# A change to a kernel

A Trainium2 kernel in raw Bass. Each change is traced through the code before it is run; then its result is given, and at the end why.

## The inputs

From the reference program:

~~~python
D_MODEL = 1024
BATCH = 1
SEQ = 256
DEPTH = 2
N_MIXERS = 2
N_MLSTM = (DEPTH + 1) // 2
N_HGRN = DEPTH // 2
CHUNK = 64
M_HEADS = 8
M_DV = D_MODEL // M_HEADS
M_DQK = M_DV // 2
M_QK = M_HEADS * M_DQK
M_V = M_HEADS * M_DV
M_PROJ = 2 * M_QK + 2 * M_V + 2 * M_HEADS
CONV_K = 4
IGATE_CAP = 15.0
HG_EXPAND = 128
HG_HEADS = D_MODEL // HG_EXPAND
HG_DK = HG_EXPAND
HG_DV = D_MODEL // HG_HEADS
HG_PROJ = 2 * HG_HEADS * HG_DK + 2 * D_MODEL
D_FF = 2816
N_EXPERTS = 8
TOP_K = 2
D_FF_EXPERT = D_FF // 2
EPS = 1e-6
NEG = -1e30
F_FLOOR = 1e-30
DEPTH_2 = 1
MEM_LEN = 256
MOBA_HEADS = 8
MOBA_HEAD_DIM = 64
MOBA_BLOCK = 256
MOBA_TOPK = 3
FOX_HEADS = 8
FOX_HEAD_DIM = 64
MEM_HEADS = 4
MEM_HEAD_DIM = 128
Q_BLOCK = 128
ROPE_THETA = 500000.0
ROPE_FRACTION_DIV = 4
N_BRANCHES = 3
D_FF_2 = ((-((-8 * D_MODEL) // 3)) + 255) // 256 * 256
NORM_EPS = 1e-6
MOBA_WIDTH = MOBA_HEADS * MOBA_HEAD_DIM
FOX_WIDTH = FOX_HEADS * FOX_HEAD_DIM
MEM_WIDTH = MEM_HEADS * MEM_HEAD_DIM
def setup_inputs(seed=0):
    out = dict(first_inputs(seed))
    for name, value in second_inputs(seed + 1).items():
        if name != "x":
            out[name + "_2"] = value
    return out
def setup_inputs(seed=0):
    import zlib
    import numpy as np
    out = dict(_drawn_inputs(seed))
    spreads = {}
    factors = {'norm1_w': 3.685,
     'norm2_w': 2.859,
     'm_i_bias': 8.0,
     'm_conv_b': 8.0,
     'm_norm_w': 6.537,
     'h_norm_w': 4.588,
     'g_q_moba_2': 4.199,
     'g_k_moba_2': 5.651,
     'g_q_fox_2': 4.697,
     'g_k_fox_2': 4.615,
     'g_q_mem_2': 8.0,
     'g_k_mem_2': 8.0,
     'g_mem_2': 5.847,
     'b_forget_2': 32.272}
    for name, (base, spread) in spreads.items():
        noise = np.random.default_rng([zlib.crc32(name.encode()), seed]).standard_normal(out[name].shape)
        drawn = base * np.exp(spread * noise) if base else spread * noise
        out[name] = jnp.asarray(drawn.astype(out[name].dtype))
    for name, factor in factors.items():
        out[name] = (out[name] * factor).astype(out[name].dtype)
    return out
~~~

## The kernel

This version passes the check below. Parts that the changes do not touch are left out, as marked.

~~~python
from contextlib import ExitStack
import numpy as np
import concourse.bass as bass
from concourse import mybir
SEQ, D = 256, 1024
KT = D // 128
TT = SEQ // 128
M_HEADS, M_DQK, M_DV = 8, 64, 128
M_QK, M_V = M_HEADS * M_DQK, M_HEADS * M_DV
H_HEADS, H_D = 8, 128
D_FF, N_EXPERTS = 2816, 8
D_GROUP = D_FF // 2
# ... lines 13 to 24 left out
C_ID, C_CAUSAL, C_CAUSALT, C_COS, C_SIN, C_FOX, C_RANK, C_LEVEL = 0, 128, 256, 384, 400, 416, 434, 448
# ... lines 26 to 32 left out
PAIR_HEADS = 2 + 2 + 1 + 2 + 2 + 1 + 2 + 1
PAIR_FFN = PAIR_HEADS + 2 + 1 + 2 + 2
PAIR_LEVELS = PAIR_FFN + 16 + 2 + 2
# ... lines 36 to 62 left out
FEATURE_TPS = (2, 4, 6, 8, 10, 12, 20, 22)
QK_TPS = FEATURE_TPS[-2] - 7
FEATURE_PAIRS = (3, PAIR_HEADS + 1, PAIR_FFN - 1, PAIR_LEVELS - 1,
# ... lines 66 to 95 left out
def shape_constants():
# ... lines 97 to 102 left out
    half = rot // 2
    inv = (1.0 / (np.float32(500000.0) ** (np.arange(half, dtype=np.float32) * np.float32(2.0) / np.float32(rot))))
    ang = np.arange(SEQ, dtype=np.float32)[:, None] * inv.astype(np.float32)[None, :]
    for i in range(TT):
        c[:, C_COS + half * i:C_COS + half * (i + 1)] = np.cos(ang[128 * i:128 * (i + 1)])
        c[:, C_SIN + half * i:C_SIN + half * (i + 1)] = np.sin(ang[128 * i:128 * (i + 1)])
# ... lines 109 to 121 left out
def build(nc, t, out):
# ... lines 123 to 125 left out
    with ctx:
# ... lines 127 to 129 left out
        def sem(name):
            return ctx.enter_context(nc.semaphore(name))
# ... lines 132 to 135 left out
        AH = sb("AH", [128, KT, SEQ], fr)
        AL = sb("AL", [128, KT, SEQ], fr)
# ... lines 138 to 153 left out
        with ExitStack() as plain:
            AF = plain.enter_context(nc.sbuf_tensor("AF", [128, KT, SEQ], fp))
            TS = plain.enter_context(nc.sbuf_tensor("TS", [128, TT, D], fp))
# ... lines 157 to 162 left out
        ps = ctx.enter_context(nc.psum_tensor("ps", [128, 8, 512], fp))
# ... lines 164 to 185 left out
        w_used = sem("w_used")
        ada_used = sem("ada_used")
        ada_sum, gate_in, late_gate = sem("ada_sum"), sem("gate_in"), sem("late_gate")
        ps_free = sem("ps_free")
        silu_done, hid_done = sem("silu_done"), sem("hid_done")
        rows_in, small_in, cst_in, x_in, late_in = (sem("rows_in"), sem("small_in"), sem("cst_in"), sem("x_in"),
                                                    sem("late_in"))
        vec_step, act_step = sem("vec_step"), sem("act_step")
        c_in, c_tp, late_small = sem("c_in"), sem("c_tp"), sem("late_small")
        cleared, ones_set, consts_set = sem("cleared"), sem("ones_set"), sem("consts_set")
        rows_t, vec_set, cond_set = sem("rows_t"), sem("vec_set"), sem("cond_set")
        x_ready, x_part, tile_used, f_high = sem("x_ready"), sem("x_part"), sem("tile_used"), sem("f_high")
        sq_done = sem("sq_done")
        ts_ready, tp_done, a_ready = sem("ts_ready"), sem("tp_done"), sem("a_ready")
        small_mm = sem("small_mm")
        g_vec, g_act = sem("g_vec"), sem("g_act")
        conv_done, ogs_set, qk_silu = sem("conv_done"), sem("ogs_set"), sem("qk_silu")
        v_set = sem("v_set")
        col_tp, cols_set = sem("col_tp"), sem("cols_set")
        m_sc, m_exp, m_pt, m_o, heads_done = (sem("m_sc"), sem("m_exp"), sem("m_pt"), sem("m_o"), sem("heads_done"))
        h_act, h_vec, f_set, u_free = sem("h_act"), sem("h_vec"), sem("f_set"), sem("u_free")
        l_kq, l_mm, l_free = sem("l_kq"), sem("l_mm"), [sem("l_free0"), sem("l_free1")]
        n_ts, n_high, h_ready = sem("n_ts"), sem("n_high"), sem("h_ready")
        mem_in, sum_clear, fox_w_set = sem("mem_in"), sem("sum_clear"), sem("fox_w_set")
        half_set, hn_half, mod_set = sem("half_set"), sem("hn_half"), sem("mod_set")
        head_out = sem("head_out")
        at_clear = sem("at_clear")
        tokens_set, crowd_set = sem("tokens_set"), sem("crowd_set")
        pick_set, place_tp, place_set = sem("pick_set"), sem("place_tp"), sem("place_set")
        e_gather, e_high, e_in = sem("e_gather"), sem("e_high"), sem("e_in")
        e_silu, e_prod, e_tp, e_hidden = sem("e_silu"), sem("e_prod"), sem("e_tp"), sem("e_hidden")
        e_set, e_low, e_back = sem("e_set"), sem("e_low"), sem("e_back")
        e_hh, t_split, t_back = sem("e_hh"), sem("t_split"), sem("t_back")
        fcum_set, qk_ready, qk_set = sem("fcum_set"), sem("qk_ready"), sem("qk_set")
        fox_set = sem("fox_set")
# ... lines 221 to 226 stand in the diff
            return ap.rearrange("p (i n) -> p i n", i=TT)
        qk = Z[:, 0:2048].rearrange("p (k t) -> p k t", k=KT)
        vx = Z[:, 2048:2048 + TT * M_HEADS * 129].rearrange("p (i h e) -> p i h e", i=TT, h=M_HEADS)
        og = tok(Z[:, 4352:6400])
        em = Z[:, 6400:7168].rearrange("p (b n) -> p b n", b=2)
        pt = Z[:, 7168:7936].rearrange("p (b n) -> p b n", b=2)
        rows = Z[0:8, 7936:7936 + 8 * SEQ].rearrange("p (r t) -> p r t", r=8)
        high_row = Z[64:72, 7936 + 6 * SEQ:7936 + 7 * SEQ]
        hv = tok(Z[:, 2048:4096])
        at = Z[:, 6400:8448].rearrange("p (g n) -> p g n", g=16)
        ax = Z[:, 8448:9472].rearrange("p (h n) -> p h n", h=H_HEADS)
        flatA = AF[:, :, :].rearrange("p k t -> p (k t)")
        flatT = TS[:, :, :].rearrange("p i n -> p (i n)")
        hq, hk, hb = acc[:, 0, :], acc[:, 1, :], acc[:, 2, :]
        def h_decay(j, c):
            if j == 0:
                return flatA[:, 1024 * c:1024 * c + 1024]
            n = 1024 >> j
            base = 2048 - (4096 >> j)
            return hb[:, base + c * n:base + (c + 1) * n]
        Y = tok(Z[:, 0:2048])
        sil = Z[:, 2048:3072].rearrange("p (b n) -> p b n", b=2)
        hid = Z[:, 3072:4096].rearrange("p (b n) -> p b n", b=2)
        fwb = GB[:, 0, :]
        late_sums = Z[:, 0:2048]
        e_hid = acc[:, 1, :].rearrange("p (b j n) -> p b j n", b=2, j=TT)
        e_out_h, e_out_l = tok(z_back[:, 0:2048]), tok(z_back[:, 2048:4096])
        chosen, place = tok(z_back[:, 4096:4608]), tok(z_back[:, 4608:5120])
        numbers = Z[:, 4096:4352]
        upto = Z[:, 4352:4480]
        raw_at = [raw[:, i, :] for i in range(N_RAW)] + [acc[:, 0, :], acc[:, 2, :], Z[:, 2048:4096]]
        qkv = Z[:, 0:7168].rearrange("p (j i n) -> p j i n", j=7, i=TT)
        mkv = Z[:, 7168:9216].rearrange("p (j i n) -> p j i n", j=2, i=TT)
        prb = Z[:, 9216:10240].rearrange("p (b n) -> p b n", b=2)
        pts = GB[:, 0, :].rearrange("p (b n) -> p b n", b=2)
# ... lines 262 to 280 left out
        class Walk:
# ... lines 282 to 296 left out
            def next_pair(self):
                p, b = self.pair, self.pb
                self.pair, self.pb = p + 1, (b + 1) % 4
                return p, 2 * b
# ... lines 301 to 313 left out
        LEAD = 2
# ... lines 315 to 319 left out
        def _(sp):
# ... lines 321 to 367 left out
            def half(w, names, e, side=lambda j: None):
# ... lines 369 to 392 left out
            for e in range(2):
                half(w, ("ffn_w_gate", "ffn_w_up", "ffn_w_down"), e, lambda j: ffn_ada(e, j))
# ... lines 395 to 423 left out
            with sp.Fori(0, 2) as e:
                half(w.after_groups(e), ("w_gate_2", "w_up_2", "w_down_2"), e)
# ... lines 426 to 440 left out
        def _(act):
            steps = [0]
            def link(ins):
                steps[0] += 1
                ins.then_inc(act_step, 1)
                act.wait_ge(act_step, steps[0])
            act.dma_start(cst[:, C_ID:C_ID + 128], t["shape_consts"][:, C_ID:C_ID + 128]).then_inc(cst_in, 16)
            act.dma_start(TS[V_C:V_C + 8, 1, 0:128], t["c"].rearrange("a b -> (a b)").rearrange("(r p) -> r p", p=128))\
               .then_inc(c_in, 16)
            act.dma_start(X[:, :, :], t["x"][0].rearrange("(i p) n -> p i n", p=128)).then_inc(x_in, 16)
            for name, r0, n in (("norm1_w", V_NORM1, 16), ("norm2_w", V_NORM2, 16),
                                ("m_conv_w", V_CONVW, 32), ("m_conv_b", V_CONVB, 8), ("m_norm_w", V_MNORM, 8),
                                ("h_lb_logits", V_LB, 8), ("h_norm_w", V_HNORM, 8), ("g_mix_2", V_GMIX, 8),
                                ("g_mem_2", V_GMEM, 8), ("g_ffn_2", V_GFFN, 8)):
                flat = "a b c -> (a b c)" if len(t[name].shape) == 3 else "a b -> (a b)"
                act.dma_start(TS[r0:r0 + n, 1, 0:128],
                              t[name].rearrange(flat).rearrange("(r p) -> r p", p=128)).then_inc(rows_in, 16)
            act.dma_start(TS[0:96, 1, 128:256],
                          t["ada_b"].rearrange("l n -> (l n)").rearrange("(r p) -> r p", p=128)).then_inc(rows_in, 16)
            act.wait_ge(c_tp, 1)
            act.activation(cond[:, :], ps[:, 3, 0:8], ACT.Silu).then_inc(cond_set, 1)
            def hi(w, n=UNIT):
                s, full = w.next_raw()
                u, h = w.next_unit()
                act.wait_ge(raw_full[s], full)
                at_least(act, w_used, u - N_HL + 1)
                act.activation(whi[:, h, 0:n], raw_at[s][:, 0:n], ACT.Copy).then_inc(w_hi, 1)
            def his(w, k):
                for _ in range(k):
                    hi(w)
            def skip_raw(w, n):
                for _ in range(n):
                    w.next_raw()
            roots = [0]
            def root(n, c0=0):
                roots[0] += 1
                act.wait_ge(root_in, roots[0])
                act.activation(rs[:, c0:c0 + n], rs[:, c0:c0 + n], ACT.Sqrt).then_inc(root_out, 1)
            halves_set = [0]
# ... lines 480 to 485 stand in the diff
                    src = ps[:, bank + k // 2, SEQ * (k % 2):SEQ * (k % 2) + SEQ]
                    if shift is None:
                        ins = act.activation(AF[:, 4 + k, :], src, ACT.Identity, scale=scale[:, 4 + k:5 + k])
                    else:
                        ins = act.activation(AF[:, 4 + k, :], src, ACT.Identity, bias=shift[:, 4 + k:5 + k],
                                             scale=scale[:, 4 + k:5 + k])
                if split:
                    link(ins)
                    ins = act.activation(AH[:, 4:8, :], AF[:, 4:8, :], ACT.Copy)
                ins.then_inc(half_set, 1)
            def features_high(scale, qs=(0, 1)):
                n = halves_set[0]
                halves_set[0] += qs[-1]
                for q in qs:
                    act.wait_ge(tp_done, FEATURE_TPS[n] - 1 + q)
                    bank = 2 * ((FEATURE_PAIRS[n] - 1 + q) % 4)
                    for k in range(4):
                        kk = 4 * q + k
                        act.activation(AH[:, kk, :], ps[:, bank + k // 2, SEQ * (k % 2):SEQ * (k % 2) + SEQ], ACT.Identity,
                                       scale=scale if isinstance(scale, float) else scale[:, kk:kk + 1]).then_inc(f_high, 1)
            def squares(src):
                for i in range(TT):
                    act.activation(AF[:, 4 * i:4 * i + 4, :].rearrange("p k t -> p (k t)"), src[:, i, :], ACT.Square,
                                   accum_out=ss[:, i:i + 1]).then_inc(sq_done, 1)
                root(2)
            def first_squares(n):
                act.activation(idle_col, idle_col, ACT.Sqrt)
                act.wait_ge(x_part, 3 * n + 1)
                for i in range(TT):
                    act.activation(flatA[:, 512 * i:512 * i + 512], X[:, i, 0:512], ACT.Square, accum_out=ss[:, i:i + 1])\
                       .then_inc(sq_done, 1)
            def second_squares(n):
                for i in range(TT):
                    act.wait_ge(x_part, 3 * n + 2 + i)
# ... lines 520 to 522 left out
            def group(w, side=lambda j: None, begin=0):
# ... lines 524 to 535 left out
                for _ in range(8):
                    w.next_pair()
# ... lines 538 to 548 left out
            def memory_high(bank, q):
                for k in range(4):
                    kk = 4 * q + k
                    ins = act.activation(AH[:, kk, :], ps[:, bank + k // 2, SEQ * (k % 2):SEQ * (k % 2) + SEQ], ACT.Identity,
                                         scale=vec[:, V_GMEM + kk:V_GMEM + kk + 1])
                ins.then_inc(e_high, 1)
            def expert_input(v, n, tiles, qs=(0, 1), last=False):
                for q in qs:
                    act.wait_ge(e_gather, n + q + 1)
                    _, bank = v.next_pair()
# ... lines 559 to 561 left out
                    act.activation(AH[:, 4 * q:4 * q + 4, 0:128 * tiles], features_of(bank, 4, tiles), ACT.Copy)\
                       .then_inc(e_high, 1)
            def expert(v, e, tiles, last=False):
                first = v.unit - LEAD
                banks = [2 * ((v.pb + i) % 4) for i in range(E_PAIRS)]
                def silu(c):
                    act.wait_ge(w_used, first + 4 * c + 2)
# ... lines 569 to 571 left out
                def output(c):
                    act.wait_ge(w_used, first + 12 + 3 * (c + 1))
# ... lines 574 to 605 left out
            def two_experts(v, e, last=False):
                first = v.unit - LEAD
                banks = [2 * ((v.pb + i) % 4) for i in range(E_PAIRS_2)]
                def silu(x, c):
                    act.wait_ge(w_used, first + 18 * x + 4 * c + 2)
                    n, bank = E_COLS[c][1], banks[E_GU[x][c]]
                    act.activation(e_hid[:, c % 2, x, 0:n], ps[:, bank, 0:n], ACT.Silu).then_inc(e_silu, 1)
                def output(x, c):
                    act.wait_ge(w_used, first + 18 * x + 12 + 3 * (c + 1))
# ... lines 615 to 621 left out
                def next_input(q):
# ... lines 623 to 626 left out
                    act.activation(AH[:, 4 * q:4 * q + 4, :], features_of(banks[E_GATHER[q]], 4, TT), ACT.Copy)\
# ... lines 628 to 681 left out
            act.activation(rows[:, 0, :], rows[:, 0, :], ACT.Tanh, bias=bias8[0:8, 2:3], scale=1.0 / 15.0)
            link(act.activation(rows[:, 3, :], rows[:, 2, :], ACT.Exp, scale=-1.0))
            act.activation(rows[:, 3, :], rows[:, 3, :], ACT.Ln, bias=1.0).then_inc(g_act, 1)
            take(M_BEFORE[5:7])
            act.wait_ge(g_vec, 2)
            act.activation(rows[:, 7, :], rows[:, 7, :], ACT.Exp, scale=-1.0).then_inc(g_act, 1)
# ... lines 688 to 692 left out
            def values_out(c):
# ... lines 694 to 700 left out
                act.sem_inc(ps_free, 1)
# ... lines 702 to 704 left out
            def output_gate(c):
                act.wait_ge(w_used, 10 + 2 * c)
                act.activation(og[:, :, 512 * c:512 * c + 512], ps[:, 6:8, :], ACT.Tanh, scale=0.5).then_inc(ogs_set, 1)
                act.wait_ge(ogs_set, c + 1)
                act.sem_inc(ps_free, 1)
# ... lines 710 to 719 left out
            for slot in range(M_HEADS + 1):
                if slot in (3, 7):
                    output_gate(slot // 4)
                if slot < M_HEADS:
# ... lines 724 to 727 left out
                    act.activation(em[:, h % 2, 0:256], ps[:, bank, 0:256], ACT.Exp, bias=gcol[:, 0, h:h + 1], scale=-1.0)
                    act.activation(em[:, h % 2, 256:384], ps[:, bank, 256:384], ACT.Exp, bias=gcol[:, 1, h:h + 1],
                                   scale=-1.0).then_inc(m_exp, 1)
# ... lines 731 to 769 left out
            w.next_pair(), w.next_pair()
# ... lines 771 to 790 left out
            def forget_out(c):
# ... lines 792 to 796 left out
                act.activation(hk[:, cut].rearrange("p (b n) -> p b n", b=2), src, ACT.Sigmoid, scale=-1.0).then_inc(u_free, 1)
                act.wait_ge(u_free, 2 * c + 1)
                act.wait_ge(h_vec, 2)
                for k in range(4 * c, 4 * c + 4):
                    one = slice(SEQ * k, SEQ * k + SEQ)
                    ins = act.activation(flatA[:, one], flatA[:, one], ACT.Identity, bias=lbc[:, k:k + 1],
                                         scale=lbc[:, 8 + k:9 + k])
                ins.then_inc(f_set, 1)
                for k in range(4 * c, 4 * c + 4):
                    one = slice(SEQ * k, SEQ * k + SEQ)
                    act.activation(hk[:, one], hk[:, one], ACT.Identity, scale=lbc[:, 8 + k:9 + k])
# ... lines 808 to 841 left out
            def normed_high(c):
# ... lines 843 to 845 left out
                for k in range(4):
                    kk = 4 * c + k
                    act.activation(HH[:, kk, :], ps[:, bank + k // 2, SEQ * (k % 2):SEQ * (k % 2) + SEQ], ACT.Identity,
                                   scale=vec[:, V_HNORM + kk:V_HNORM + kk + 1]).then_inc(n_high, 1)
# ... lines 850 to 894 left out
            second_half(scl, mod[:, 2, :], split=False)
# ... lines 896 to 922 left out
            def memory_out(c):
# ... lines 924 to 926 left out
                act.sem_inc(ps_free, 1)
# ... lines 928 to 948 left out
            def block_out(j):
# ... lines 950 to 952 left out
                act.sem_inc(ps_free, 1)
            def transposed_out(n):
                b, which = NORMED[n][3:5]
                act.wait_ge(tp_done, QK_TPS + n)
# ... lines 957 to 960 left out
                act.sem_inc(ps_free, 1)
# ... lines 962 to 966 left out
            def fox_rows():
                act.wait_ge(fcum_set, 1)
                for h in range(A_HEADS):
                    ins = act.activation(fox_l[:, h, :], fcum, ACT.Identity, bias=cst[:, C_FOX + 10 + h:C_FOX + 11 + h],
                                         scale=cst[:, C_FOX + 2 + h:C_FOX + 3 + h])
                ins.then_inc(fox_set, 1)
            for j in range(7):
                hi(w)
                if j == 1:
                    act.wait_ge(g_vec, 4)
                    link(act.activation(frow[:, 2, :], frow[:, 1, :], ACT.Exp, scale=-1.0))
                    act.activation(frow[:, 2, :], frow[:, 2, :], ACT.Ln, bias=1.0).then_inc(g_act, 1)
# ... lines 979 to 989 left out
            def exponential(gh):
# ... lines 991 to 995 left out
                for k, (c0, n) in enumerate(((0, n0), (n0, 256))):
                    ins = act.activation(prb[:, gh % 2, c0:c0 + n], ps[:, bank, c0:c0 + n], ACT.Exp,
                                         bias=nmx[:, 2 * (gh % 2) + k:2 * (gh % 2) + k + 1], scale=dh ** -0.5,
                                         accum_out=rsum[:, 2 * (gh % 2) + k:2 * (gh % 2) + k + 1])
                ins.then_inc(t_exp, 1)
            def gate(u):
                _, b, c, _ = ATT_UNITS[u]
                act.wait_ge(w_used, first_unit + u + 1)
                act.activation(gate_at[b][c], ps[:, att_bank(u):att_bank(u) + 2, :], ACT.Tanh, scale=0.5)\
                   .then_inc(g_tanh, 1)
                act.wait_ge(g_tanh, 2 * b + c + 1)
                act.sem_inc(ps_free, 1)
# ... lines 1008 to 1010 left out
                    exponential(2 * slot)
                    exponential(2 * slot + 1)
                his(w, len(units) - 1)
                if ATT_UNITS[units[-1]][3] == 4:
                    gate(units[-1])
            his(w, len(ATT_UNITS) - ATT_INSIDE)
            features_high(0.5)
            his(w, 3)
            first_squares(3)
            hi(w)
            second_squares(3)
            features_high(vec[:, V_GFFN:V_GFFN + 8])
            w.pair, w.pb = PAIR_FFN2, PAIR_FFN2 % 4
            group(w, begin=LEAD)
            his(w, LEAD)
            group(w, begin=LEAD)
        @block.tensor
        def _(pe):
            w = Walk()
            stage = [0]
            def pair(w):
                p, bank = w.next_pair()
                at_least(pe, ps_free, p - 3)
                return bank
            def three(o, sh, sl, mh, ml, first, last):
                pe.matmul(o, sh, mh, start=first, stop=False)
                pe.matmul(o, sh, ml, start=False, stop=False)
                return pe.matmul(o, sl, mh, start=False, stop=last)
            inputs, halves_in = [0], [0]
            def input_half(q):
                if halves_in[0] < 2 * inputs[0] and q == halves_in[0] % 2:
                    halves_in[0] += 1
                    pe.wait_ge(a_ready, halves_in[0])
            def t_unit(w, bank, n=256, between=lambda: None):
                u, h = w.next_unit()
# ... lines 1046 to 1059 stand in the diff
                u, h = w.next_unit()
                if sh is AH:
                    input_half(k0 // 4)
                pe.wait_ge(w_lo, u + 1)
                wh = whi[:, h, 0:nk * n].rearrange("p (k n) -> p k n", k=nk)
                wl = wlo[:, h, 0:nk * n].rearrange("p (k n) -> p k n", k=nk)
                for i in range(tiles):
                    for k in range(nk):
                        kk = k0 + k
                        cut = slice(128 * (t0 + i), 128 * (t0 + i + 1))
                        ins = three(ps[:, bank + i, 0:n], sh[:, s0 + kk, cut], sl[:, s0 + kk, cut], wh[:, k, :], wl[:, k, :],
                                    kk == 0, kk == kts - 1)
                    if i == 0:
                        between()
                        if by_tile:
                            ins.then_inc(tile_used, 1)
                ins.then_inc(w_used, 1)
            def m_matrix(w, chunks, by_tile=False):
                for c in range(chunks):
                    bank = pair(w)
                    for k0 in (0, 4):
                        m_unit(w, bank, k0, 4, KT, by_tile=by_tile and c == chunks - 1 and k0 == 4)
            def keep_busy(w, n, bank=None):
                if bank is None:
                    at_least(pe, ps_free, w.pair - 3)
                    bank = 2 * w.pb
                for _ in range(n):
                    pe.matmul(ps[:, bank, 0:SEQ], ident, ones[:, :], start=True, stop=True)
            def transposes(w, before=0):
                stage[0] += 1
                keep_busy(w, before)
                for q in range(2):
                    pe.wait_ge(ts_ready, 2 * stage[0] - 1 + q)
                    bank = pair(w)
                    for k in range(4):
# ... lines 1095 to 1097 left out
                    ins.then_inc(tp_done, 1)
            def new_input(whole=False):
                inputs[0] += 1
                if whole:
                    halves_in[0] = 2 * inputs[0]
                    pe.wait_ge(a_ready, halves_in[0])
# ... lines 1104 to 1113 left out
            def group(w, between=lambda: None):
# ... lines 1115 to 1119 left out
                between()
# ... lines 1121 to 1144 left out
            def expert(w, e, tiles, last=False):
# ... lines 1146 to 1159 left out
                for c, (_, n) in enumerate(E_COLS):
                    for first in (True, False):
                        bank = pair(w)
                        for k0 in (0, 4):
                            if c == 0 and first:
# ... lines 1165 to 1199 left out
            def two_experts(w, e, last=False):
# ... lines 1201 to 1219 left out
                for x in range(2):
                    if x:
                        late = pair(w)
                        w.next_pair()
                    for c, (_, n) in enumerate(E_COLS):
# ... lines 1225 to 1232 left out
                        if c == 1:
                            hidden_tp(pair(w), x, 0)
                            w.next_pair()
# ... lines 1236 to 1262 left out
                if last:
                    pe.sem_inc(ps_free, N_EXPERTS * E_PAIRS - N_EXPERTS // 2 * E_PAIRS_2)
# ... lines 1265 to 1330 left out
            def m_gate_half(n):
                c, k0, i = n // 4, 4 * (n // 2 % 2), n % 2
                if i == 0:
                    if k0 == 0:
                        p, _ = w.next_pair()
                        if c:
                            pe.wait_ge(ps_free, p)
# ... lines 1338 to 1341 left out
                wh = whi[:, h_, :].rearrange("p (k n) -> p k n", k=4)
                wl = wlo[:, h_, :].rearrange("p (k n) -> p k n", k=4)
                for k in range(4):
                    kk = k0 + k
                    ins = three(ps[:, 6 + i, :], AH[:, kk, 128 * i:128 * (i + 1)], AL[:, kk, 128 * i:128 * (i + 1)],
                                wh[:, k, :], wl[:, k, :], kk == 0, kk == KT - 1)
# ... lines 1348 to 1353 left out
            for slot in range(M_HEADS + 1):
# ... lines 1355 to 1360 left out
                if slot == M_HEADS - 1:
                    p, _ = w.next_pair()
                    pe.wait_ge(ps_free, p)
# ... lines 1364 to 1372 left out
            def normed_half(q):
# ... lines 1374 to 1378 left out
                ins.then_inc(tp_done, 1)
# ... lines 1380 to 1479 left out
            for u in range(16):
                j = u // 2
                if u % 2 == 0:
                    pe.wait_ge(ps_free, PAIR_LEVELS - 3 + min(j, 1))
                    at_least(pe, u_free, j - 1)
                if u < 8:
                    t_unit(w, h_unit_bank(j) + u % 2, between=lambda: h_steps(u, 0))
                else:
                    m_unit(w, h_unit_bank(j), 4 * (u % 2), 4, KT, between=lambda: h_steps(u, 0))
                if u == 0:
                    pe.wait_ge(ps_free, PAIR_LEVELS)
# ... lines 1491 to 1548 left out
            def mixed_transposes(q):
# ... lines 1550 to 1555 left out
                ins.then_inc(tp_done, 1)
            m_unit(w, bank, 4, 4, KT, between=lambda: mixed_transposes(0))
# ... lines 1558 to 1560 left out
            def qk_transposes(n):
# ... lines 1562 to 1568 left out
                ins.then_inc(tp_done, 1)
            assert w.pair == PAIR_QKV
            for j in range(7):
# ... lines 1572 to 1576 left out
                if j == 0:
                    bank = pair(w)
                    pe.wait_ge(fox_w_set, 1)
                    for k in range(KT):
                        ins = three(ps[0:40, bank, 0:SEQ], fox_w_high[:, k, :], fox_w_low[:, k, :], AH[:, k, :], AL[:, k, :],
# ... lines 1582 to 1586 left out
            pe.wait_ge(ps_free, w.pair)
# ... lines 1588 to 1645 left out
            def stream_half(u, i):
                kind, b, c, k0 = ATT_UNITS[u]
                if i == 0:
                    if kind == "b":
                        pe.wait_ge(t_y, 4 * b + 4)
                    if k0 == 0:
                        p, _ = w.next_pair()
                        pe.wait_ge(ps_free, p if u < ATT_INSIDE else p - 2)
                    n, unit_at[u] = w.next_unit()
                    pe.wait_ge(w_lo, n + 1)
                wh = whi[:, unit_at[u], :].rearrange("p (k n) -> p k n", k=4)
                wl = wlo[:, unit_at[u], :].rearrange("p (k n) -> p k n", k=4)
                sh, sl, s0, kts = (AH, AL, k0, KT) if kind == "g" else (HH, HL, 4 * b, 4)
                for k in range(4):
                    ins = three(ps[:, att_bank(u) + i, :], sh[:, s0 + k, 128 * i:128 * (i + 1)],
                                sl[:, s0 + k, 128 * i:128 * (i + 1)], wh[:, k, :], wl[:, k, :],
# ... lines 1662 to 1685 left out
            pe.wait_ge(ps_free, w.pair)
            keep_busy(w, 3)
            pe.wait_ge(ts_ready, 2 * 8)
            for q in range(2):
# ... lines 1690 to 1694 left out
                ins.then_inc(tp_done, 1)
# ... lines 1696 to 1706 left out
        def _(dve):
            steps = [0]
            def link_count(n):
                dve.sem_inc(vec_step, n)
            def link(ins):
                steps[0] = steps[0] + 1
                ins.then_inc(vec_step, 1)
                dve.wait_ge(vec_step, steps[0])
# ... lines 1715 to 1717 left out
            def free(w, ins):
                w.next_pair()
                ins.then_inc(ps_free, 1)
                dve.wait_ge(ps_free, w.pair)
# ... lines 1722 to 1754 left out
            def root(n, width, c0=0, first=None, whole=True):
                m, y, s = ms[:, c0:c0 + n], rs[:, c0:c0 + n], nt[:, c0:c0 + n]
                if first is None:
                    link(dve.tensor_scalar(m, ss[:, c0:c0 + n], 1.0 / width, EPS, ALU.mult, ALU.add))
                else:
                    link(dve.scalar_tensor_tensor(m, ss[:, 2:4], 1.0 / width, first, ALU.mult, ALU.add))
                dve.reciprocal(y, m).then_inc(root_in, 1)
                counts["root"] += 1
                dve.wait_ge(root_out, counts["root"])
# ... lines 1764 to 1768 left out
            counts = dict(half=0, set=0, high=0, root=0, sq=0, ts=0, tp=0, a=0)
            def row_scales(by_parts, whole=True):
                counts["sq"] += 2
                dve.wait_ge(sq_done, counts["sq"])
                if by_parts:
                    first = nt[:, 2:4]
                    link(dve.tensor_scalar(first, ss[:, 0:2], 1.0 / D, EPS, ALU.mult, ALU.add))
                    counts["sq"] += 2
                    dve.wait_ge(sq_done, counts["sq"])
                    root(2, D, first=first, whole=whole)
                else:
                    root(2, D, whole=whole)
            def normalise(src, by_parts=False):
# ... lines 1782 to 1787 left out
                counts["ts"] += 2
            def features_low(w, scale, qs=(0, 1), frees=(1, 1)):
                for q in qs:
                    counts["tp"] += 1
                    bank = bank_of(w)
                    for k in range(4):
                        kk = 4 * q + k
                        dve.wait_ge(f_high, counts["high"] + 2 * (k // 2) + 2)
                        ins = dve.scalar_tensor_tensor(AL[:, kk, :], ps[:, bank + k // 2, SEQ * (k % 2):SEQ * (k % 2) + SEQ],
                                                       scale if isinstance(scale, float) else scale[:, kk:kk + 1],
                                                       AH[:, kk, :].bitcast(fp), ALU.mult, ALU.subtract)
                    counts["high"] += 4
                    ins.then_inc(a_ready, 1)
                    counts["a"] += 1
                    dve.wait_ge(a_ready, counts["a"])
                    w.next_pair()
                    if frees[q]:
                        dve.sem_inc(ps_free, frees[q])
                if qs[-1]:
                    assert w.pair == FEATURE_PAIRS[counts["half"]] + 1
                    counts["half"] += 1
            def to_features(w, scale, shift=None, split=True):
                for q in range(2):
                    counts["tp"] += 1
                    if q:
                        counts["half"] += 1
                        counts["set"] += 1
                        dve.wait_ge(half_set, counts["set"])
                        assert w.pair == FEATURE_PAIRS[counts["half"] - 1]
                        w.next_pair()
                        dve.sem_inc(ps_free, 1)
                        if split:
                            dve.tensor_tensor(AL[:, 4:8, :], AF[:, 4:8, :], AH[:, 4:8, :].bitcast(fp), ALU.subtract)\
                               .then_inc(a_ready, 1)
                            counts["a"] += 1
# ... lines 1823 to 1829 stand in the diff
                            ins = dve.tensor_scalar(AF[:, kk, :], src, scale[:, kk:kk + 1], None, ALU.mult)
# ... lines 1831 to 1839 stand in the diff
                       .then_inc(a_ready, 1)
                    counts["a"] += 1
                if not split:
                    dve.sem_inc(a_ready, 2)
                    counts["a"] += 2
                dve.wait_ge(a_ready, counts["a"])
            def norm_scale(scale_cols, norm_cols):
                link(dve.scalar_tensor_tensor(scl, scale_cols, 1.0, norm_cols, ALU.add, ALU.mult))
            def residual(w, c, used, gate=None, tile=None, s=None):
                bank = bank_of(w)
                cut = slice(512 * c, 512 * c + 512)
                tmp = tok(flatA[:, 1024 * c:1024 * c + 1024])
                if tile is None:
                    dve.wait_ge(w_used, used)
                    if gate is None:
                        free(w, dve.tensor_tensor(X[:, :, cut], X[:, :, cut], ps[:, bank:bank + 2, :], ALU.add))
                        if s is not None:
                            dve.sem_inc(s, 1)
                        return
                    for i in range(TT):
                        ins = dve.tensor_tensor(tmp[:, i, :], ps[:, bank + i, :], gate[:, cut], ALU.mult)
                    free(w, ins)
                    ins = dve.tensor_tensor(X[:, :, cut], X[:, :, cut], tmp, ALU.add)
                    if s is None:
                        link(ins)
                    else:
                        ins.then_inc(s, 1)
                    return
                for i in range(TT):
                    if i == 0:
                        dve.wait_ge(tile_used, tile)
                    else:
                        dve.wait_ge(w_used, used)
                    if gate is None:
                        ins = dve.tensor_tensor(X[:, i, cut], X[:, i, cut], ps[:, bank + i, :], ALU.add)
# ... lines 1875 to 1879 left out
                w.next_pair()
                dve.sem_inc(ps_free, 1)
            def out_matrix(w, ahead, tile, units=(2, 4), ready=0):
                first = w.unit - LEAD - ready
                los(w, 2 - ready)
                residual(w, 0, first + units[0], GB[:, 0, :], s=x_part)
                ahead()
                residual(w, 1, first + units[1], GB[:, 0, :], tile, x_part)
            def columns(w, m0, layer, f0):
                bank = bank_of(w)
                free(w, dve.tensor_tensor(mod[:, m0:m0 + 2, :], ps[:, bank, 0:16].rearrange("p (a k) -> p a k", a=2),
# ... lines 1891 to 1895 left out
            def evac_t(w, c, done):
# ... lines 1897 to 1899 left out
                free(w, dve.tensor_tensor(hid[:, c % 2, 0:n], sil[:, c % 2, 0:n], ps[:, bank + 1, 0:n], ALU.mult))
# ... lines 1901 to 1906 left out
            def group_from(w, first, first_unit, done, side, gate, tile, s, hidden_out):
                for j in range(first, 18):
# ... lines 1909 to 1915 left out
            def groups(w, gate, tiles, s, side=lambda e, j: None, last=False, between=lambda: None,
                       hidden_out=lambda: None):
                first_unit, done = w.unit - LEAD, w.hidden
                for e in range(2):
# ... lines 1920 to 1922 left out
                    if e == 0:
# ... lines 1924 to 1927 left out
                        between()
# ... lines 1929 to 1940 left out
            for k in range(KT):
                ada_unit(w, acc[:, 0, :], k)
                if k == 1:
                    dve.wait_ge(rows_t, 1)
                    dve.tensor_copy(vec[:, :], ps[:, 0, 0:128]).then_inc(vec_set, 1)
                    free(w, dve.tensor_copy(adab[:, :], ps[:, 1, 0:96]))
# ... lines 1947 to 1962 left out
            dve.sem_inc(mod_set, 1)
# ... lines 1964 to 1974 left out
            free(w, dve.tensor_scalar(rows[:, 1, :], ps[32:40, bank, 0:SEQ], bias8[32:40, 1:2], None, ALU.add))
# ... lines 1976 to 1985 left out
            def convolve(q):
# ... lines 1987 to 2000 left out
                free(w, ins)
                dve.sem_inc(conv_done, 1)
# ... lines 2003 to 2006 left out
            w.next_pair()
# ... lines 2008 to 2010 left out
            w.next_pair()
            dve.sem_inc(ps_free, 1)
            take(M_BEFORE[11:])
            w.next_pair()
# ... lines 2015 to 2034 left out
            def norm_heads(c):
                counts["sq"] += 1
                dve.wait_ge(sq_done, counts["sq"])
# ... lines 2038 to 2054 left out
            w.next_pair(), w.next_pair()
            dve.wait_ge(ada_sum, 2)
            dve.wait_ge(gate_in, 32)
            free(w, gate_rows(0, 6))
            m_divide(M_HEADS - 1)
            dve.sem_inc(heads_done, 1)
            features_low(w, vec[:, V_MNORM:V_MNORM + 8], (0,))
            gate_heads(1)
            counts["ts"] += 2
# ... lines 2064 to 2087 left out
            def second_gate():
                dve.wait_ge(ada_sum, 4)
                free(w, gate_rows(1, bank_of(w)))
            w = groups(w, GB[:, 1, :], 3, x_part, side=ffn_ada, between=first_columns, hidden_out=second_gate)
# ... lines 2092 to 2141 left out
            def heads_out(c):
# ... lines 2143 to 2147 left out
                dve.sem_inc(l_free[n % 2], 1)
            def heads_norm(c):
                counts["sq"] += 1
                dve.wait_ge(sq_done, counts["sq"])
                root(8, M_DV, 8 * c)
                for i in range(TT):
                    half = TS[:, i, 512 * c:512 * c + 512].rearrange("p (h n) -> p h n", h=4)
                    ins = dve.tensor_tensor(half, half, rs[:, 8 * c + 4 * i:8 * c + 4 * i + 4]
# ... lines 2156 to 2161 left out
            def normed_low(c):
# ... lines 2163 to 2172 left out
                dve.sem_inc(l_free[n % 2], 1)
# ... lines 2174 to 2244 left out
            dve.sem_inc(heads_done, 1)
# ... lines 2246 to 2262 left out
            to_features(w, scl, mod[:, 2, :], split=False)
# ... lines 2264 to 2268 left out
            free(w, dve.tensor_copy(lgt, ps[:, bank, 0:16].rearrange("p (i e) -> p i e", i=TT)))
# ... lines 2270 to 2282 left out
            for i in range(TT):
                dve.wait_ge(t_split, i + 1)
                bank = bank_of(w)
                free(w, dve.tensor_tensor(t_low[:, i, :].rearrange("p (b n) -> p b n", b=2), ps[:, bank:bank + 2, :],
# ... lines 2287 to 2290 left out
            free(w, dve.tensor_reduce(mm2[:, 0, 0:1], ps[:, bank, 16:24], AX.X, ALU.max))
# ... lines 2292 to 2319 left out
            def memory_norm(j, at=(12, 13)):
                m, y, s = ms[:, 0:2], rs[:, 0:2], nt[:, 0:2]
                if j == 8:
                    counts["sq"] += 2
                    dve.wait_ge(sq_done, counts["sq"])
                    link(dve.tensor_scalar(m, ss[:, 0:2], 1.0 / D, EPS, ALU.mult, ALU.add))
                    dve.reciprocal(y, m).then_inc(root_in, 1)
                    counts["root"] += 1
                if j == 11:
                    dve.wait_ge(root_out, counts["root"])
# ... lines 2330 to 2333 left out
                if j in at:
# ... lines 2335 to 2339 left out
                    counts["ts"] += 1
            def memory_low(bank, q):
                for k in range(4):
                    kk = 4 * q + k
                    ins = dve.scalar_tensor_tensor(AL[:, kk, :], ps[:, bank + k // 2, SEQ * (k % 2):SEQ * (k % 2) + SEQ],
                                                   vec[:, V_GMEM + kk:V_GMEM + kk + 1], AH[:, kk, :].bitcast(fp),
# ... lines 2346 to 2351 left out
            def expert_low(v, n, tiles, last=False):
                for q in range(2):
                    dve.wait_ge(e_high, n + q + 1)
                    low, high = (a[:, 4 * q:4 * q + 4, 0:128 * tiles] for a in (AL, AH))
# ... lines 2356 to 2359 left out
                    v.next_pair()
                    dve.wait_ge(e_in, n + q + 1)
                    dve.sem_inc(ps_free, 1)
            def expert(v, e, tiles, last=False):
                first = v.unit - LEAD
                def product(c):
                    dve.wait_ge(e_silu, 3 * e + c + 1)
                    dve.wait_ge(w_used, first + 4 * c + 4)
                    _, _ = v.next_pair()
                    bank = bank_of(v)
                    v.next_pair()
# ... lines 2371 to 2374 left out
                    dve.sem_inc(ps_free, 2)
                def split(c):
# ... lines 2377 to 2382 left out
                    v.next_pair()
                    dve.sem_inc(ps_free, 1)
                def output_low(c):
# ... lines 2386 to 2390 left out
                    v.next_pair()
                    dve.wait_ge(e_low, 2 * e + c + 1)
                    dve.sem_inc(ps_free, 1)
                def add_back(c):
# ... lines 2395 to 2400 left out
                    v.next_pair()
                    ins.then_inc(ps_free, 1)
                for j in range(LEAD, 18 + LEAD):
# ... lines 2404 to 2406 left out
                    if j == 3:
                        dve.wait_ge(place_set, e + 1)
                        v.next_pair()
                        dve.sem_inc(ps_free, 1)
# ... lines 2411 to 2417 left out
                    if j == 10:
                        product(1)
                        split(0)
                    if j == 13:
                        product(2)
                        split(1)
                    if j == 14:
                        expert_low(v, 2 * e + 2, tiles, last)
                        split(2)
# ... lines 2427 to 2434 left out
            def two_experts(v, e, last=False):
                first = v.unit - LEAD
                banks = [2 * ((v.pb + i) % 4) for i in range(E_PAIRS_2)]
                def product(x, c):
                    dve.wait_ge(e_silu, 6 * e + 3 * x + c + 1)
                    dve.wait_ge(w_used, first + 18 * x + 4 * c + 4)
# ... lines 2441 to 2444 left out
                    dve.sem_inc(ps_free, 2 if (x, c) == (1, 0) else 1)
                def split(x, c):
# ... lines 2447 to 2452 left out
                    if c != 1:
                        dve.sem_inc(ps_free, 2 if c == 0 else 1)
                def output_low(x, c):
# ... lines 2456 to 2460 left out
                    dve.sem_inc(ps_free, 2 if last and x and c else 1)
                def add_back(x, c):
# ... lines 2463 to 2468 left out
                    ins.then_inc(ps_free, 1)
                def next_low(q):
                    dve.wait_ge(e_high, 2 * e + 2 + q + 1)
                    if last:
                        memory_low(banks[E_GATHER[q]], q)
                        dve.wait_ge(e_in, 2 * e + 2 + q + 1)
                        if q == 0:
                            dve.sem_inc(ps_free, 1)
                        return
                    low, high = (a[:, 4 * q:4 * q + 4, :] for a in (AL, AH))
# ... lines 2479 to 2481 left out
                    dve.sem_inc(ps_free, 1)
                for x in range(2):
                    for j in range(LEAD, 18 + LEAD):
# ... lines 2485 to 2492 left out
                        if x == 0 and j == 3:
                            dve.wait_ge(place_set, e + 1)
                            dve.sem_inc(ps_free, 1)
# ... lines 2496 to 2502 left out
                        if j == 10:
                            product(x, 1)
                            split(x, 0)
                        if j == 13:
                            product(x, 2)
                            split(x, 1)
                        if j == 14:
                            if x:
                                next_low(0)
                            split(x, 2)
# ... lines 2513 to 2536 left out
            base, before = steps[0], dict(counts)
            def one_expert(e, last=False):
                steps[0] = base + e * LINKS
                dve.wait_ge(ps_free, w.pair + e * E_PAIRS)
                expert(w.after_groups(e, E_PAIRS), e, TT, last)
            def one_pair(e, last=False):
                steps[0] = base + e * LINKS
                dve.wait_ge(ps_free, w.pair + e * E_PAIRS_2)
# ... lines 2545 to 2550 left out
            with dve.Else():
                counts.update(before)
# ... lines 2553 to 2559 left out
            dve.wait_ge(ps_free, w.pair)
# ... lines 2561 to 2577 left out
            w.next_pair(), w.next_pair()
# ... lines 2579 to 2584 left out
            def forget_first():
# ... lines 2586 to 2588 left out
                free(w, dve.tensor_scalar(frow[:, 0, :], ps[0:40, bank, 0:SEQ], bias8[0:40, 3:4], None, ALU.add))
# ... lines 2590 to 2603 left out
            def norm_block(n):
                blk, g0, dh = NORMED[n][:3]
                counts["sq"] += 1
                dve.wait_ge(sq_done, counts["sq"])
# ... lines 2608 to 2631 left out
            for j in range(7):
# ... lines 2633 to 2635 left out
                w.next_pair()
                if j >= 2:
                    w.next_pair()
# ... lines 2639 to 2644 left out
            w.next_pair()
# ... lines 2646 to 2677 left out
            def merge(u):
# ... lines 2679 to 2684 left out
                free(w, dve.scalar_tensor_tensor(dst, gate_at[b][c], 1.0, ps[:, bank:bank + 2, :], ALU.add, ALU.mult))
                if b:
                    link(dve.tensor_tensor(TS[:, :, cut], TS[:, :, cut], dst, ALU.add))
            def finish(u):
# ... lines 2689 to 2691 left out
                elif k0 == 4:
                    w.next_pair()
# ... lines 2694 to 2720 left out
            counts["ts"] += 2
            dve.sem_inc(ts_ready, 2)
# ... lines 2723 to 2736 left out
def kernel(**inputs):
# ... lines 2738 to 2740 left out
    arrays = {f"in_{n}": np.ascontiguousarray(inputs[n]) for n in _INPUTS}
# ... lines 2742 to 2748 left out
~~~

## The check

Each version is built for the chip and then run in the instruction-level simulator with its race detector on. The run must end, and the outputs must be finite and agree with the reference within bounds. A version can fail by a data race, a semaphore race, a deadlock, NaN or inf, wrong values, a read of memory that it has not written, or a refusal by the build. The simulator fills memory that was never written with NaN and refuses most reads of bytes that still belong to an earlier tile.

## Change 1, to the kernel above

~~~diff
--- before.py
+++ after.py
@@ -221,6 +221,7 @@
         t_s, t_max, t_exp, t_p, t_tp, t_pt, t_o, t_y = (sem("t_s"), sem("t_max"), sem("t_exp"), sem("t_p"),
                                                         sem("t_tp"), sem("t_pt"), sem("t_o"), sem("t_y"))
         g_tanh = sem("g_tanh")
+        quarter_set = sem("quarter_set")
         root_in, root_out = sem("root_in"), sem("root_out")
         out_ready, out_done = sem("out_ready"), sem("out_done")
         def tok(ap):
@@ -480,6 +481,13 @@
             def second_half(scale, shift=None, split=True):
                 n = halves_set[0]
                 halves_set[0] += 1
+                if split:
+                    act.wait_ge(tp_done, FEATURE_TPS[n] - 1)
+                    first = 2 * ((FEATURE_PAIRS[n] - 1) % 4) + 1
+                    for k in (2, 3):
+                        ins = act.activation(AF[:, k, :], ps[:, first, SEQ * (k % 2):SEQ * (k % 2) + SEQ], ACT.Identity,
+                                             bias=shift[:, k:k + 1], scale=scale[:, k:k + 1])
+                    ins.then_inc(quarter_set, 1)
                 act.wait_ge(tp_done, FEATURE_TPS[n])
                 bank = 2 * (FEATURE_PAIRS[n] % 4)
                 for k in range(4):
@@ -1046,14 +1054,17 @@
                 pe.wait_ge(w_lo, u + 1)
                 wh = whi[:, h, 0:KT * n].rearrange("p (k n) -> p k n", k=KT)
                 wl = wlo[:, h, 0:KT * n].rearrange("p (k n) -> p k n", k=KT)
-                for f in range(n // 128):
-                    for k in range(KT):
-                        if k % 4 == 0:
-                            input_half(k // 4)
-                        ins = three(ps[:, bank, SEQ * f:SEQ * (f + 1)], wh[:, k, 128 * f:128 * (f + 1)],
-                                    wl[:, k, 128 * f:128 * (f + 1)], AH[:, k, :], AL[:, k, :], k == 0, k == KT - 1)
-                    if f == 0:
-                        between()
+                first = halves_in[0] < 2 * inputs[0]
+                for q in range(2 if first else 1):
+                    for f in range(n // 128):
+                        for k in range(4 * q, 4 * q + 4) if first else range(KT):
+                            if k % 4 == 0:
+                                input_half(k // 4)
+                            ins = three(ps[:, bank, SEQ * f:SEQ * (f + 1)], wh[:, k, 128 * f:128 * (f + 1)],
+                                        wl[:, k, 128 * f:128 * (f + 1)], AH[:, k, :], AL[:, k, :], k == 0 and not (first and f),
+                                        k == KT - 1 and not (first and f + 1 < n // 128))
+                        if f == 0 and (q or not first):
+                            between()
                 ins.then_inc(w_used, 1)
             def m_unit(w, bank, k0, nk, kts, sh=AH, sl=AL, s0=0, n=512, tiles=TT, t0=0, between=lambda: None,
                        by_tile=False):
@@ -1823,7 +1834,7 @@
                         continue
                     dve.wait_ge(tp_done, counts["tp"])
                     bank = bank_of(w)
-                    for k in range(4):
+                    for k in range(2 if split else 4):
                         kk = 4 * q + k
                         src = ps[:, bank + k // 2, SEQ * (k % 2):SEQ * (k % 2) + SEQ]
                         if shift is None:
@@ -1831,9 +1842,13 @@
                         else:
                             ins = dve.tensor_scalar(AF[:, kk, :], src, scale[:, kk:kk + 1], shift[:, kk:kk + 1],
                                                     ALU.mult, ALU.add)
-                    free(w, ins)
                     if not split:
+                        free(w, ins)
                         continue
+                    link(ins)
+                    dve.wait_ge(quarter_set, counts["half"] + 1)
+                    w.next_pair()
+                    dve.sem_inc(ps_free, 1)
                     half_ = slice(4 * q, 4 * q + 4)
                     link(dve.tensor_copy(AH[:, half_, :], AF[:, half_, :]))
                     dve.tensor_tensor(AL[:, half_, :], AF[:, half_, :], AH[:, half_, :].bitcast(fp), ALU.subtract)\
~~~

### Trace

1. The hunks, in order.
 - Hunk 1 adds one semaphore, `quarter_set`.
 - Hunk 2 (ScalarE, `second_half`): with `split`, waits `tp_done`, reads the second bank of the first half's pair, writes `AF[:, 2:4, :]` and increments `quarter_set` once.
 - Hunk 3 (TensorE, `t_unit`): for a fresh input, runs k 0..3 for every f, then k 4..7; start and stop flags change; `between()` moves.
 - Hunk 4 (VectorE, `to_features`): in the first half writes only `AF[:, 0:2, :]` when `split`.
 - Hunk 5: `free(w, ins)` stays for `not split`; with `split`, a `link`, a wait on `quarter_set` at `counts["half"] + 1`, then `w.next_pair()` and `dve.sem_inc(ps_free, 1)`.

2. Hunk 2, banks. For n = 0, `FEATURE_PAIRS[0]` is 3 and `FEATURE_TPS[0]` is 2. ACT waits `tp_done` >= 1 and reads bank `2 * ((3 - 1) % 4) + 1` = 5. The second half, unchanged, reads from bank `2 * (3 % 4)` = 6. VectorE's first half has k = 0, 1 and `bank + k // 2` = 4. Do the two engines meet in one bank? VectorE reads 4 and ACT reads 5; the Trainium skill's PSUM page makes the collision a matter of the same bank and quadrant, so none arises here. The next transposes go into pair 3, banks 6 and 7, also apart.

3. Hunk 2, operands. ACT reads fp32 PSUM and writes SBUF, with per-partition `bias` and `scale` columns, as the following loop over `AF[:, 4 + k, :]` does. The operands are legal. Could `scale` and `shift` be unwritten at the earlier wait? The call sites with `split` are in lines left out, so the order of `norm_scale` against `ts_ready` cannot be settled here.

4. Hunk 2, older users of `AF[:, 2:4]`. `first_squares` writes `flatA[:, 512 * i:512 * i + 512]`, which for i = 1 is k = 2, 3. That is ACT's own earlier write, with `sq_done` on it; VectorE waits `sq_done` in `row_scales` before making the normalised rows that lead to `ts_ready`, the transposes and `tp_done`. The chain orders the new write after the squares. `residual` also uses `flatA` as `tmp`, but its adds raise `x_part`, which `first_squares` waits for.

5. Hunk 3, flags with n = 256 and a fresh input. f = 0 occupies columns 0:256 and f = 1 columns 256:512 of the same bank. The order is (q0,f0), (q0,f1), (q1,f0), (q1,f1). `start` is true only for f = 0, k = 0. Is f = 1's first matmul then adding to old data? The skill's PSUM page says `first_mm` clears the bits over the whole 2 KiB bank, and a matmul without it overwrites where the bit is clear. The f = 0 start clears columns 256:512 too, and f = 0 writes set bits only in its own columns. So f = 1, k = 0 overwrites, and its later products accumulate. Had f = 1 kept a start, it would have cleared f = 0's bits mid-sum; the new condition avoids exactly that.

6. Stop and single-f cases. For f = 0, k = 7 stop is false as 1 < 2; for f = 1, k = 7 it is true. For n = 128, f = 0 only: start at k = 0, stop at k = 7 since 1 < 1 is false.

7. Hunk 3, input waits. `first` is `halves_in[0] < 2 * inputs[0]`, say 0 < 2. At (q0,f0), k = 0 `input_half(0)` waits `a_ready` and sets `halves_in` to 1. At (q0,f1), k = 0: 0 == 1 % 2 fails, so no wait. At (q1,f0), k = 4: 1 == 1, wait for 2. At (q1,f1): 2 < 2 fails. Each half is awaited once, before its first use. `between()` runs once, at q = 1, f = 0. Its matmuls in this unit's bank could clear f = 1's bits; the bodies are mostly left out, so nothing is claimed there.

8. Hunk 5, `ps_free`. The old `free` advanced the pair and counted one after VectorE's last read. The new lines link `ins`, wait for ACT's read through `quarter_set`, then advance and count one. Count and order are kept, provided the wait can be met with the right value.

9. Hunk 5, that value. Who raises `quarter_set`? Only `ins.then_inc(quarter_set, 1)`, inside `if split:` of `second_half`. What does VectorE compare with? `dve.wait_ge(quarter_set, counts["half"] + 1)`. `counts["half"]` rises in two places:
 - `to_features`, at q = 1, split or not;
 - `features_low`, when `qs[-1]` is nonzero: `counts["half"] += 1`.
 `features_high`, ACT's partner of `features_low`, raises `halves_set[0]` but never `quarter_set`. So are the two counters equal at every split input?

10. First input: `counts["half"]` = 0, so the wait is for 1. ACT's first `second_half` gives 1. It passes, and `counts["half"]` becomes 1.

11. Second feature input: the mLSTM output after the heads, `features_low(w, vec[:, V_MNORM:V_MNORM + 8], (0,))`. With `(0,)`, `qs[-1]` is 0 and nothing is counted; the other half's call, in lines left out, counts it. That it is entry 1 agrees with `FEATURE_PAIRS[1]` = `PAIR_HEADS + 1` and the assert `w.pair == FEATURE_PAIRS[counts["half"]] + 1`. Afterwards `counts["half"]` = 2, while `quarter_set` stays at 1.

12. Third entry: `PAIR_FFN - 1`, the first layer's FFN input. Its call is in the lines left out. The default is `split=True`, and a dense FFN through `t_unit` reads both `AH` and `AL` by `three`; the printed `split=False` call is the one that leaves `AL` alone. For a split call, VectorE waits for `quarter_set` >= 3. ACT's second split call raises it to 2. The next raise belongs to a later input, entry 3.

13. Can ACT run ahead to that raise? It first has to reach `act.wait_ge(tp_done, FEATURE_TPS[3] - 1)` = 7. Those transposes need `ts_ready` from VectorE, which is held at entry 2. TensorE meanwhile waits `a_ready` for the FFN input, which VectorE raises only after the wait. So the three engines wait on each other for ever.

14. Does another counter excuse it? The older handshake uses `dve.wait_ge(half_set, counts["set"])`, with `counts["set"]` raised only in `to_features`, matching `half_set`, which only `second_half` raises. The new wait takes the other count, and the inputs made by `features_low` make the two differ. If entry 2 were somehow not split, the next split entry would be worse off, its target being larger still.

15. Weighing. The grouped accumulation of hunk 3 and the bank split of hunk 2 hold on the printed lines; the ordering of `scale` at its earlier read stays open and is only possible. The `quarter_set` target of 3 against at most 2 increments is met on every schedule, at the second split input. The forecast is a hang there.

Verdict before the run: it deadlocks (chance of passing: 4 in 100).

### Result

The version deadlocked.

~~~text
DeadlockException: Deadlock detected!
simulate(): machine quiescent with 42 timeline(s) still parked — deadlock:
  core 0 I-11108: parked on SemWait { wait: SyncWait { sync_type: semaphore, id: 204, ant_name: Some("quarter_set"), wait_mode: sem_ge_imm, wait_value: Some(3), wait_reg: None }, receive_overhead_ns: 11 }
  core 0 I-134: parked on SemWait { wait: SyncWait { sync_type: semaphore, id: 107, ant_name: Some("w_lo"), wait_mode: sem_ge_imm, wait_value: Some(19), wait_reg: None }, receive_overhead_ns: 0 }
  core 0 I-3311: parked on SemWait { wait: SyncWait { sync_type: semaphore, id: 139, ant_name: Some("a_ready"), wait_mode: sem_ge_imm, wait_value: Some(5), wait_reg: None }, receive_overhead_ns: 29 }
~~~

## Trying a fix

Steps 9 to 12 found it: I-11108 waits for `quarter_set` >= 3, the value of `counts["half"] + 1` after a `features_low` input, with at most 2 raises. The list is cut to three of 42 waits. The repair below counts split inputs alone; `counts["set"]` includes unsplit ones too.

~~~diff
--- before.py
+++ after.py
@@ -1778,5 +1778,5 @@
                 if whole:
                     link(dve.tensor_tensor(y, y, s, ALU.mult))
-            counts = dict(half=0, set=0, high=0, root=0, sq=0, ts=0, tp=0, a=0)
+            counts = dict(half=0, quarter=0, set=0, high=0, root=0, sq=0, ts=0, tp=0, a=0)
             def row_scales(by_parts, whole=True):
                 counts["sq"] += 2
@@ -1847,5 +1847,6 @@
                         continue
                     link(ins)
-                    dve.wait_ge(quarter_set, counts["half"] + 1)
+                    counts["quarter"] += 1
+                    dve.wait_ge(quarter_set, counts["quarter"])
                     w.next_pair()
                     dve.sem_inc(ps_free, 1)
~~~

`counts["quarter"]` rises once per split `to_features` call, as `quarter_set` does per split `second_half` call, so the targets become 1, 2 and so on, and the hang should end. Left-out lines keep two risks open: ACT's earlier read of `scale` and `shift`, and a `between()` that runs while the second column group is unfinished. Both look ordered or in separate banks, so a pass is likely. Chance of passing: 85 in 100.

The patched version passed the check.

The pass confirms that a target counting only split inputs ends the hang, and in the simulator it also clears the forecast's two risks. The forecast's "Both look ordered or in separate banks" was a guess at left-out lines. The patch cures the fault, adds no order and gives up no part of the change. Hunks 2 and 3 were not tested alone, and the patched version was not run on a chip.

## Why change 1 failed

A wait for at least a count ends only if increments that do not themselves depend on that wait can reach the count, so a running target has to keep step with the raises of its semaphore; in the code `half_set` has `counts["set"]` beside it for this. Before the change no such target was needed here: VectorE read the whole first half itself, and `free(w, ins)` released the pair on its own last read.

A chip would hang too: the debugging page of the Trainium skill names unsatisfiable semaphore waits as a cause (not run).

The trace in hindsight. The forecast before the run was right. Step 9 decided it by listing every place where `counts["half"]` rises against the single raise of `quarter_set`; steps 11 to 13 carried that to the hang, and these steps hold. Step 12 inferred from the default `split=True` and the dense use of `AH` and `AL` that the third input is split, since its call is left out; the message's target settles that. Step 11 also took the other half of the `features_low` count from a left-out call, and the same value confirms it.

Step 3's doubt about `scale` and step 7's about `between()` could not be settled from the printed lines. The patched version keeps both pieces of code and passes in the simulator.

To carry over. When a wait takes its target from a Python counter, list every place that advances the counter and every place that raises the semaphore, and recount target and increments at every use, not only the first.
